# Timing of the deferred transposes that turn finished attention outputs into split left operands for the branch projections

A Trainium2 kernel in Tile, reviewed for correctness before it was run.

## The reference

~~~python
import jax, jax.numpy as jnp
from jax import lax
import numpy as np
D_MODEL = 2048
BATCH = 1
SEQ = 512
DEPTH = 1
CHUNK = 64
N_PREV = 8
N_BAND = N_PREV + 1
MEM_LEN = 256
HEAD_DIM = 128
W_A = 512
CONV_WIDTH = 3
H_B = 8
W_B = H_B * HEAD_DIM
H_M = 4
W_M = H_M * HEAD_DIM
N_BRANCH = 3
MAX_REL = 256
EPS = 1e-6
SPLIT_SIZES = (W_A, W_A, W_A, W_A,
               W_B, W_B, W_B, W_B,
               W_M, W_M,
               D_MODEL, D_MODEL, D_MODEL)
N_IN = sum(SPLIT_SIZES)
kernel_name = "hybrid_gated_conv_chunkattn_memory"
def rms_norm(x, g):
    xf = x.astype(jnp.float32)
    y = xf * lax.rsqrt(jnp.mean(xf * xf, axis=-1, keepdims=True) + EPS)
    return (y * g.astype(jnp.float32)).astype(x.dtype)
def short_conv_mixer(b, c, xin, conv_w):
    u = c * xin
    s = u.shape[1]
    up = jnp.pad(u, ((0, 0), (CONV_WIDTH - 1, 0), (0, 0)))
    y = up[:, 0:s] * conv_w[0]
    for tap in range(1, CONV_WIDTH):
        y = y + up[:, tap:tap + s] * conv_w[tap]
    return b * y
def relative_bias(rel_table):
    j = jnp.arange(N_BAND, dtype=jnp.int32)[:, None, None]
    iq = jnp.arange(CHUNK, dtype=jnp.int32)[None, :, None]
    ik = jnp.arange(CHUNK, dtype=jnp.int32)[None, None, :]
    rel = (N_PREV - j) * CHUNK + iq - ik
    idx = jnp.clip(rel, -MAX_REL, MAX_REL) + MAX_REL
    bias = rel_table[idx]
    return jnp.transpose(bias, (3, 1, 0, 2))[:, None]
def chunk_band_attention(q, k, v, q_g, k_g, rel_table):
    bsz, s, h, dh = q.shape
    nc = s // CHUNK
    q = rms_norm(q, q_g) * (dh ** -0.5)
    k = rms_norm(k, k_g)
    qc = q.reshape(bsz, nc, CHUNK, h, dh)
    pad = ((0, 0), (N_PREV, 0), (0, 0), (0, 0), (0, 0))
    kp = jnp.pad(k.reshape(bsz, nc, CHUNK, h, dh), pad)
    vp = jnp.pad(v.reshape(bsz, nc, CHUNK, h, dh), pad)
    scores = jnp.stack([jnp.einsum('bnqhd,bnkhd->bhnqk', qc, kp[:, j:j + nc])
                        for j in range(N_BAND)], axis=4).astype(jnp.float32)
    scores = scores + relative_bias(rel_table).astype(jnp.float32)
    valid = (jnp.arange(nc)[:, None] - N_PREV + jnp.arange(N_BAND)[None, :]) >= 0
    scores = jnp.where(valid.reshape(1, 1, nc, 1, N_BAND, 1), scores, -1e30)
    p = jax.nn.softmax(scores.reshape(bsz, h, nc, CHUNK, N_BAND * CHUNK), axis=-1)
    p = p.reshape(bsz, h, nc, CHUNK, N_BAND, CHUNK).astype(v.dtype)
    out = jnp.einsum('bhnqk,bnkhd->bnqhd', p[:, :, :, :, 0], vp[:, 0:nc])
    for j in range(1, N_BAND):
        out = out + jnp.einsum('bhnqk,bnkhd->bnqhd', p[:, :, :, :, j], vp[:, j:j + nc])
    return out.reshape(bsz, s, h * dh)
def memory_attention(q, mk, mv, q_g, k_g):
    bsz, s, h, dh = q.shape
    q = rms_norm(q, q_g) * (dh ** -0.5)
    mk = rms_norm(mk, k_g)
    sc = jnp.einsum('bshd,bmhd->bhsm', q, mk).astype(jnp.float32)
    p = jax.nn.softmax(sc, axis=-1).astype(mv.dtype)
    return jnp.einsum('bhsm,bmhd->bshd', p, mv).reshape(bsz, s, h * dh)
def setup_inputs(seed: int = 0) -> dict:
    key = jax.random.key(seed)
    ks = jax.random.split(key, 20)
    f32 = jnp.float32
    nrm = lambda k, shape, scale: jax.random.normal(k, shape, f32) * scale
    return {
        "x": nrm(ks[0], (BATCH, SEQ, D_MODEL), 1.0),
        "mem": nrm(ks[1], (BATCH, MEM_LEN, D_MODEL), 1.0),
        "norm_g": 1.0 + nrm(ks[2], (DEPTH, D_MODEL), 0.02),
        "w_in": nrm(ks[3], (DEPTH, D_MODEL, N_IN), D_MODEL ** -0.5),
        "b_gate": nrm(ks[4], (DEPTH, N_BRANCH, D_MODEL), 0.02),
        "conv_w": nrm(ks[5], (DEPTH, CONV_WIDTH, W_A), CONV_WIDTH ** -0.5),
        "q_norm_g": 1.0 + nrm(ks[6], (DEPTH, HEAD_DIM), 0.02),
        "k_norm_g": 1.0 + nrm(ks[7], (DEPTH, HEAD_DIM), 0.02),
        "rel_table": nrm(ks[8], (DEPTH, 2 * MAX_REL + 1, H_B), 0.5),
        "mem_norm_g": 1.0 + nrm(ks[9], (DEPTH, D_MODEL), 0.02),
        "w_mem_kv": nrm(ks[10], (DEPTH, D_MODEL, 2 * W_M), D_MODEL ** -0.5),
        "mq_norm_g": 1.0 + nrm(ks[11], (DEPTH, HEAD_DIM), 0.02),
        "mk_norm_g": 1.0 + nrm(ks[12], (DEPTH, HEAD_DIM), 0.02),
        "w_branch_a": nrm(ks[13], (DEPTH, W_A, D_MODEL), W_A ** -0.5),
        "w_branch_b": nrm(ks[14], (DEPTH, W_B, D_MODEL), W_B ** -0.5),
        "w_branch_m": nrm(ks[15], (DEPTH, W_M, D_MODEL), W_M ** -0.5),
        "w_out": nrm(ks[16], (DEPTH, D_MODEL, D_MODEL), (2.0 * DEPTH * D_MODEL) ** -0.5),
    }
def reference(x, mem, norm_g, w_in, b_gate, conv_w, q_norm_g, k_norm_g, rel_table,
              mem_norm_g, w_mem_kv, mq_norm_g, mk_norm_g, w_branch_a, w_branch_b,
              w_branch_m, w_out):
    bsz, s, _ = x.shape
    offsets = np.cumsum(SPLIT_SIZES)[:-1].tolist()
    for l in range(DEPTH):
        h = rms_norm(x, norm_g[l])
        proj = h @ w_in[l]
        (a_b, a_c, a_x, a_z, q, k, v, b_z, mq, m_z,
         g_a, g_b, g_m) = jnp.split(proj, offsets, axis=-1)
        ya = short_conv_mixer(a_b, a_c, a_x, conv_w[l]) * jax.nn.silu(a_z)
        ya = ya @ w_branch_a[l]
        yb = chunk_band_attention(q.reshape(bsz, s, H_B, HEAD_DIM),
                                  k.reshape(bsz, s, H_B, HEAD_DIM),
                                  v.reshape(bsz, s, H_B, HEAD_DIM),
                                  q_norm_g[l], k_norm_g[l], rel_table[l])
        yb = (yb * jax.nn.silu(b_z)) @ w_branch_b[l]
        mkv = rms_norm(mem, mem_norm_g[l]) @ w_mem_kv[l]
        mk, mv = jnp.split(mkv, 2, axis=-1)
        ym = memory_attention(mq.reshape(bsz, s, H_M, HEAD_DIM),
                              mk.reshape(bsz, MEM_LEN, H_M, HEAD_DIM),
                              mv.reshape(bsz, MEM_LEN, H_M, HEAD_DIM),
                              mq_norm_g[l], mk_norm_g[l])
        ym = (ym * jax.nn.silu(m_z)) @ w_branch_m[l]
        merged = (jax.nn.sigmoid(g_a + b_gate[l, 0]) * ya
                  + jax.nn.sigmoid(g_b + b_gate[l, 1]) * yb
                  + jax.nn.sigmoid(g_m + b_gate[l, 2]) * ym)
        x = x + merged @ w_out[l]
    return x
_drawn_inputs = setup_inputs
def setup_inputs(seed=0):
    import zlib
    import numpy as np
    out = dict(_drawn_inputs(seed))
    spreads = {}
    factors = {'norm_g': 5.846,
     'b_gate': 8.0,
     'q_norm_g': 64.0,
     'k_norm_g': 64.0,
     'rel_table': 35.968,
     'mem_norm_g': 64.0,
     'mq_norm_g': 64.0,
     'mk_norm_g': 64.0}
    for name, (base, spread) in spreads.items():
        noise = np.random.default_rng([zlib.crc32(name.encode()), seed]).standard_normal(out[name].shape)
        drawn = base * np.exp(spread * noise) if base else spread * noise
        out[name] = __import__('jax').numpy.asarray(drawn.astype(out[name].dtype))
    for name, factor in factors.items():
        out[name] = (out[name] * factor).astype(out[name].dtype)
    return out
~~~

## The kernel before

This version read memory that it had not written, or went out of bounds:

~~~text
RuntimeError: Attempt to read data for sbuf tensor ym_hi_9477 (id: 1568) accessed memory that's potentially conflicting with
  - v0_8025 (line 75, id: 1235)
~~~

~~~python
import heapq
from contextlib import ExitStack
import numpy as np
import concourse.bass as bass
import concourse.tile as tile
from concourse import mybir
from concourse.masks import make_identity
from concourse._compat import with_exitstack
F32 = mybir.dt.float32
F32R = mybir.dt.float32r
AF = mybir.ActivationFunctionType
ALU = mybir.AluOpType
AX = mybir.AxisListType
PSUM = bass.MemoryType.PSUM
P = 128
D = 2048
S = 512
MEM = 256
NK = D // P
NT = S // P
NMT = MEM // P
DH = 128
HB = 8
HM = 4
KB = 2
EPS = 1e-6
NEG = -1.0e30
ZLEN = 639
A_B, A_C, A_X, A_Z = 0, 512, 1024, 1536
C_Q, C_K, C_V, C_BZ = 2048, 3072, 4096, 5120
C_MQ, C_MZ = 6144, 6656
G_A, G_B, G_M = 7168, 9216, 11264
class Engine:
    def __init__(self, tc, engine):
        self.tc, self.engine, self.last = tc, engine, None
    def __getattr__(self, op):
        def call(*args, **kwargs):
            ins = getattr(self.engine, op)(*args, **kwargs)
            if self.last is not None:
                dep = mybir.DependencyInfo(mybir.DependencyClass.NoSync, mybir.DependencyReason.DATA)
                self.tc.add_manual_dep(ins.ins, self.last, dep, reason="in order")
            self.last = ins.ins.name
            return ins
        return call
class Step:
    def __init__(self, mm, split=None):
        self.mm, self.split = mm, split
        self.loads, self.adds, self.post = [], [], []
@with_exitstack
def trunk_layer(ctx: ExitStack, tc, x, mem, gx, gm, w_in, w_kv, bg, cw, hg, relz, w_a, w_b, w_m, w_o, out):
    nc = tc.nc
    PE, ACT, DVE = Engine(tc, nc.tensor), Engine(tc, nc.scalar), Engine(tc, nc.vector)
    POOL, SP = Engine(tc, nc.gpsimd), Engine(tc, nc.sync)
    cst = ctx.enter_context(tc.tile_pool(name="cst", bufs=1))
    big = ctx.enter_context(tc.tile_pool(name="big", bufs=1))
    ring = ctx.enter_context(tc.tile_pool(name="ring", bufs=12))
    wst = ctx.enter_context(tc.tile_pool(name="wst", bufs=3))
    cel = ctx.enter_context(tc.tile_pool(name="cel", bufs=12))
    two = ctx.enter_context(tc.tile_pool(name="two", bufs=2))
    sml = ctx.enter_context(tc.tile_pool(name="sml", bufs=3))
    psp = ctx.enter_context(tc.tile_pool(name="psp", bufs=8, space=PSUM))
    dram = ctx.enter_context(tc.tile_pool(name="dram", bufs=1, space=bass.MemoryType.DRAM))
    ident = cst.tile([P, P], F32, name="ident")
    make_identity(nc, ident)
    mhalf = cst.tile([P, 8], F32, name="mhalf")
    DVE.memset(mhalf, -0.5)
    gm_sb = cst.tile([P, NK], F32, name="gm_sb")
    gx_sb = cst.tile([P, NK], F32, name="gx_sb")
    cw_sb = cst.tile([P, 3, 4], F32, name="cw_sb")
    hg_sb = cst.tile([P, 4], F32, name="hg_sb")
    qg = cst.tile([P, 4], F32, name="qg")
    junk = cst.tile([P, S], F32, name="junk")
    rm = [cst.tile([P, 1], F32, name=f"rm{t}") for t in range(NMT)]
    def slot(i, name, shape=(P, 4, S), dtype=F32):
        return big.tile(list(shape), dtype, tag=f"s{i}", name=name)
    def cell(name, shape=(P, S)):
        return cel.tile(list(shape), F32, tag="c", name=name)
    def raw_tile(name, shape=(P, KB, S)):
        return ring.tile(list(shape), F32, tag="raw", name=name)
    def bank(name, shape=(P, S)):
        return psp.tile(list(shape), F32, tag="ps", name=name)
    steps, later, todo, at = [], [], [], {}
    clock, seq, budget = [0], [0], [0.0]
    LOAD, SPLIT, TASK = 6, 2, 1.35
    def after(n, fn):
        seq[0] += 1
        heapq.heappush(later, (clock[0] + n, seq[0], fn))
    def at_step(i, fn):
        at.setdefault(i, []).append(fn)
    def task(cost, fn):
        todo.append((cost, fn))
    def run_steps():
        for i in range(-LOAD, len(steps)):
            clock[0] = i
            if i + LOAD < len(steps):
                for fn in steps[i + LOAD].loads:
                    fn()
            if i >= 0:
                for fn in steps[i].adds:
                    fn()
            if 0 <= i + SPLIT < len(steps) and steps[i + SPLIT].split:
                steps[i + SPLIT].split()
            if i >= 0:
                steps[i].mm()
                for fn in steps[i].post:
                    fn()
            for fn in at.pop(i, []):
                fn()
            while later and later[0][0] <= i:
                heapq.heappop(later)[2]()
            budget[0] = min(budget[0] + TASK, TASK)
            while todo and budget[0] > 0:
                cost, fn = todo.pop(0)
                budget[0] -= cost
                fn()
        flush()
    def flush():
        while later or todo:
            if later:
                clock[0] = max(clock[0], later[0][0])
                heapq.heappop(later)[2]()
            else:
                todo.pop(0)[1]()
    def rstd_of(ss, n, scale, name, r=None):
        v = sml.tile([P, n], F32, tag="rv", name=f"v_{name}")
        DVE.tensor_scalar(v, ss, scale, EPS, ALU.mult, ALU.add)
        if r is None:
            r = sml.tile([P, n], F32, tag="rr", name=f"r_{name}")
        POOL.tensor_tensor(r, v, mhalf[:, :n], op=ALU.pow)
        t = sml.tile([P, n], F32, tag="rt", name=f"t_{name}")
        DVE.tensor_mul(t, r, r)
        DVE.tensor_mul(t, t, v)
        DVE.tensor_scalar(t, t, -0.5, 1.5, ALU.mult, ALU.add)
        DVE.tensor_mul(r, r, t)
        return r
    def squares(xt, name):
        ss4 = sml.tile([P, 4], F32, tag="ss4", name=f"ss4_{name}")
        for j in range(4):
            ACT.activation(junk, xt[:, j, :], AF.Square, accum_out=ss4[:, j:j + 1])
        return ss4
    def row_rstd(ss4, name, r=None):
        ss = sml.tile([P, 1], F32, tag="ss", name=f"ss_{name}")
        DVE.tensor_reduce(ss, ss4, axis=AX.X, op=ALU.add)
        return rstd_of(ss, 1, 1.0 / D, name, r)
    def split(hi, lo, f):
        ACT.copy(hi, f)
        DVE.tensor_tensor(lo, f, hi.bitcast(F32), op=ALU.subtract)
    def split_w(raw, name):
        hi = wst.tile([P, KB, S], F32R, tag="whi", name=f"whi_{name}")
        lo = wst.tile([P, KB, S], F32R, tag="wlo", name=f"wlo_{name}")
        split(hi, lo, raw)
        return hi, lo
    def load(src, name):
        raw = raw_tile(f"raw_{name}")
        SP.dma_start(raw, src.rearrange("(k p) n -> p k n", p=P))
        return raw
    def products(banks, w, acts, first, last, cont=False):
        whi, wlo = w
        for kk in range(KB):
            for t, ps in enumerate(banks):
                hi, lo = acts(kk, t)
                for i, (l, r) in enumerate(((hi, whi), (hi, wlo), (lo, whi))):
                    PE.matmul(ps, l, r[:, kk, :], start=first and kk == 0 and i == 0,
                              stop=last and kk == KB - 1 and i == 2, skip_group_check=cont)
    def slab(name, src, nk, act, nt, done):
        state = {}
        n = nk // KB
        for c in range(n):
            def do_load(c=c):
                state["raw", c] = load(src[c * KB * P:(c + 1) * KB * P, :], f"{name}_{c}")
            def do_split(c=c):
                state["w", c] = split_w(state["raw", c], f"{name}_{c}")
            def mm(c=c):
                if c == 0:
                    state["ps"] = [bank(f"ps_{name}_{t}") for t in range(nt)]
                products(state["ps"], state["w", c], lambda kk, t: act(c * KB + kk, t), c == 0, c == n - 1)
            st = Step(mm, do_split)
            st.loads.append(do_load)
            if c == n - 1:
                st.post.append(lambda: [done(t, state["ps"][t]) for t in range(nt)])
            steps.append(st)
    ORDER = ("P1", "P5", "P6", "P3", "P7", "P2", "P4")
    LEFT = {"P1": "A11", "P5": "S1", "P6": "S2", "P3": "S4", "P7": "S3", "P2": "A12", "P4": "A22"}
    def pair(name, left, w, done, bias=None):
        n = NK // 2 // KB
        s0 = len(steps)
        raw, ps, cs, st8 = {}, {}, {}, {}
        def loader(b, kh, nh, c):
            def fn():
                raw[b, c] = load(w(kh, nh, c), f"{name}_{b}{c}")
            return fn
        def sub(dst, a, b, c):
            return lambda: DVE.tensor_tensor(raw[dst, c], raw[a, c], raw[b, c], op=ALU.subtract)
        source = {"P1": "11", "P5": "11", "P6": "11", "P3": "22", "P7": "12", "P2": "21", "P4": "21"}
        key = {"P1": "X", "P5": "Z", "P6": "Y", "P3": "Z", "P7": "Y", "P2": "V", "P4": "Y"}
        def bias_of(i):
            return st8["bias"][:, i, :]
        def evac(p):
            b = ps[key[p]]
            new = lambda what: [cell(f"{what}_{name}{t}") for t in range(2)]
            if p == "P1":
                if bias is None:
                    cs["a"] = cs["b"] = new("pa")
                    for t in range(2):
                        ACT.copy(cs["a"][t], b[t])
                else:
                    cs["a"], cs["b"] = new("pa"), new("pb")
                    for t in range(2):
                        DVE.tensor_tensor(cs["a"][t], b[t], bias_of(0), op=ALU.add)
                        DVE.tensor_tensor(cs["b"][t], b[t], bias_of(1), op=ALU.add)
            if p == "P5":
                cs["f"] = new("pf")
                for t in range(2):
                    DVE.tensor_tensor(cs["f"][t], b[t], cs["b"][t], op=ALU.add)
            if p == "P6":
                cs["e"] = new("pe") if bias is None else cs["b"]
                for t in range(2):
                    DVE.tensor_tensor(cs["e"][t], b[t], cs["b"][t], op=ALU.add)
            if p == "P3":
                for t in range(2):
                    DVE.tensor_tensor(cs["e"][t], b[t], cs["e"][t], op=ALU.add)
                done(1, 0, cs["e"])
            if p == "P7":
                for t in range(2):
                    DVE.tensor_tensor(cs["f"][t], b[t], cs["f"][t], op=ALU.add)
                done(1, 2, cs["f"])
            if p == "P2":
                cs["g"] = new("pg")
                for t in range(2):
                    DVE.tensor_tensor(cs["g"][t], b[t], cs["a"][t], op=ALU.add)
                done(0, 0, cs["g"])
            if p == "P4":
                for t in range(2):
                    DVE.tensor_tensor(cs["a"][t], b[t], cs["a"][t], op=ALU.add)
                done(0, 2, cs["a"])
        for p in ORDER:
            for c in range(n):
                def do_split(p=p, c=c):
                    st8["w", p, c] = split_w(raw[source[p], c], f"{name}_{p}_{c}")
                def mm(p=p, c=c):
                    k = key[p]
                    if k not in ps:
                        ps[k] = [bank(f"ps{k}_{name}_{t}") for t in range(2)]
                    hi, lo = left(LEFT[p])
                    opens = p in ("P1", "P5", "P6", "P2")
                    def acts(kk, t):
                        kt, ts = c * KB + kk, slice(t * P, (t + 1) * P)
                        return hi[:, kt, ts], lo[:, kt, ts]
                    products(ps[k], st8["w", p, c], acts, opens and c == 0, c == n - 1, not opens)
                st = Step(mm, do_split)
                if c == n - 1:
                    st.post.append(lambda p=p: evac(p))
                steps.append(st)
        for c in range(n):
            steps[s0 + c].loads.append(loader("11", 0, 0, c))
            steps[s0 + 1 + c].loads.append(loader("12", 0, 1, c))
            steps[s0 + 7 + c].loads.append(loader("22", 1, 1, c))
            steps[s0 + 19 + c].loads.append(loader("21", 1, 0, c))
            steps[s0 + c].adds.append(sub("11", "12", "11", c))
            steps[s0 + 5 + c].adds.append(sub("11", "22", "11", c))
            steps[s0 + (10, 12, 14, 16)[c]].adds.append(sub("12", "22", "12", c))
            steps[s0 + (20, 21, 22, 24)[c]].adds.append(sub("21", "21", "11", c))
        if bias is not None:
            def load_bias():
                st8["bias"] = bias()
            steps[s0].loads.append(load_bias)
    S_OF = {"A11": (0, 1), "S1": (2, 3), "S2": (4, 5), "S4": (6, 7), "S3": (8, 9), "A12": (10, 11), "A22": (12, 13)}
    def piece(dst, src, t, j):
        SP.dma_start(dst[:, j, :], src[t * P:(t + 1) * P, j * S:(j + 1) * S])
    SP.dma_start(gm_sb, gm)
    mraw = [slot(t, f"mem{t}") for t in range(NMT)]
    xraw = [slot((13, 9, 8, 6)[t], f"x{t}") for t in range(NT)]
    mT = []
    def first_loads(j):
        for t in range(NMT):
            piece(mraw[t], mem, t, j)
    first_loads(0)
    def mem_piece(t, k4):
        if not mT:
            for i in range(4):
                mT.append(slot((4, 5, 10, 11)[i], f"mT{i}", (P, 8, MEM), F32R))
        pt = bank(f"pt_mem{t}_{k4}", (P, 4, P))
        for j in range(4):
            PE.transpose(pt[:, j, :], mraw[t][:, k4, j * P:(j + 1) * P], ident)
        hs = cell(f"hs_mem{t}_{k4}", (P, 4, P))
        DVE.tensor_tensor(hs, pt, gm_sb[:, 4 * k4:4 * k4 + 4].unsqueeze(2).broadcast_to([P, 4, P]), op=ALU.mult)
        i, j, ts = k4 // 2, (k4 % 2) * 4, slice(t * P, (t + 1) * P)
        hi, lo = mT[i][:, j:j + 4, ts], mT[2 + i][:, j:j + 4, ts]
        ACT.copy(hi, hs)
        POOL.tensor_tensor(lo, hs, hi.bitcast(F32), op=ALU.subtract)
    def mem_rstd(t):
        row_rstd(squares(mraw[t], f"mem{t}"), f"mem{t}", rm[t])
    def act_mem(k, t):
        ts = slice(t * P, (t + 1) * P)
        return mT[k // 8][:, k % 8, ts], mT[2 + k // 8][:, k % 8, ts]
    def heads_out(name, cells, t0, gcol, dst):
        st = {}
        n = len(cells)
        def sq(i, h2):
            if "ss" not in st:
                st["ss"] = sml.tile([P, 8], F32, tag="ss8", name=f"ss_{name}{t0}")
            for h in (2 * h2, 2 * h2 + 1):
                ACT.activation(junk[:, :DH], cells[i][:, h * DH:(h + 1) * DH], AF.Square,
                               accum_out=st["ss"][:, 4 * i + h:4 * i + h + 1])
        def rstd():
            st["r"] = rstd_of(st["ss"][:, :4 * n], 4 * n, 1.0 / DH, f"{name}{t0}")
        def scale(i):
            for h in range(4):
                hs = cells[i][:, h * DH:(h + 1) * DH]
                ACT.mul(hs, hs, st["r"][:, 4 * i + h:4 * i + h + 1])
        def turn(i):
            pt = bank(f"pq_{name}{t0 + i}", (P, 4, P))
            for h in range(4):
                PE.transpose(pt[:, h, :], cells[i][:, h * DH:(h + 1) * DH], ident)
            qt = cell(f"qt_{name}{t0 + i}", (P, 4, P))
            ACT.mul(qt, pt, gcol)
            after(2, lambda: SP.dma_start(dst(t0 + i), qt))
        for i in range(n):
            task(0.9, lambda i=i: sq(i, 0))
            task(0.9, lambda i=i: sq(i, 1))
        task(2.7, rstd)
        for i in range(n):
            task(1.1, lambda i=i: scale(i))
        for i in range(n):
            task(1.0, lambda i=i: turn(i))
    mk_d = dram.tile([P, HM, MEM], F32, name="mk_d")
    mv_d = dram.tile([P, NMT, S], F32, name="mv_d")
    mk_c = []
    def kv_steps():
        st = {"ps": {}}
        for c in range(NK // KB):
            for half in range(2):
                def do_load(c=c, half=half):
                    st["raw", c, half] = load(w_kv[c * KB * P:(c + 1) * KB * P, half * S:(half + 1) * S], f"kv{half}_{c}")
                def do_split(c=c, half=half):
                    st["w", c, half] = split_w(st["raw", c, half], f"kv{half}_{c}")
                def mm(c=c, half=half):
                    if c == 0:
                        st["ps"][half] = [bank(f"ps_kv{half}_{t}") for t in range(NMT)]
                    products(st["ps"][half], st["w", c, half], lambda kk, t: act_mem(c * KB + kk, t),
                             c == 0, c == NK // KB - 1)
                s = Step(mm, do_split)
                s.loads.append(do_load)
                if c == NK // KB - 1:
                    def post(half=half):
                        cells = []
                        for t in range(NMT):
                            kv = cell(f"kv{half}_{t}")
                            ACT.mul(kv, st["ps"][half][t], rm[t])
                            cells.append(kv)
                            if half:
                                after(2, lambda t=t, kv=kv: SP.dma_start(mv_d[:, t, :], kv))
                        if not half:
                            heads_out("mk", cells, 0, hg_sb[:, 3:4], lambda t: mk_d[:, :, t * P:(t + 1) * P])
                    s.post.append(post)
                steps.append(s)
    kv_steps()
    for j in range(1, 4):
        steps[j - 1].loads.append(lambda j=j: first_loads(j))
    steps[3].loads.append(lambda: [SP.dma_start(d, s) for d, s in ((gx_sb, gx), (hg_sb, hg), (cw_sb, cw))])
    for i in range(16):
        steps[4 + 3 * i // 4].loads.append(lambda i=i: piece(xraw[i // 4], x, i // 4, i % 4))
    for k4 in range(4):
        at_step(-3 if k4 == 0 else 2 * k4 - 2, lambda k4=k4: [mem_piece(t, k4) for t in range(NMT)])
        if k4 == 0:
            at_step(-3, lambda: None)
    for t in range(NMT):
        at_step(8 + t, lambda t=t: mem_rstd(t))
    at_step(5, lambda: DVE.tensor_scalar_mul(qg, hg_sb, float(DH) ** -0.5))
    class Blocks:
        def __init__(self, pre, slots, place):
            self.pre, self.slots, self.place, self.at, self.part = pre, slots, place, {}, {}
        def f(self, key, i):
            if key == (1, 1):
                if key not in self.part:
                    self.part[key] = [two.tile([P, 4, MEM], F32, tag="b", name=f"{self.pre}f_11{j}") for j in range(2)]
                return self.part[key][i]
            if key not in self.part:
                name = self.pre + "f_" + "".join(map(str, key))
                self.part[key] = slot(self.place[key], name, (P, 8, MEM))
            return self.part[key][:, 4 * i:4 * i + 4, :]
        def split(self, b, i, key):
            if b not in self.at:
                self.at[b] = [slot(n, f"{self.pre}{b}_{w}", (P, 8, MEM), F32R)
                              for n, w in zip(self.slots[b], ("hi", "lo"))]
            rows = slice(4 * i, 4 * i + 4)
            split(self.at[b][0][:, rows, :], self.at[b][1][:, rows, :], self.f(key, i))
        def combine(self, d, a, b, op, i):
            DVE.tensor_tensor(self.f(d, i), self.f(a, i), self.f(b, i), op=op)
        def do(self, what, i):
            if what == "s1":
                self.combine("S12", (0, 1), (1, 1), ALU.add, i)
            elif what == "s2":
                self.combine("S12", "S12", (0, 0), ALU.subtract, i)
            elif what == "s4":
                self.combine("S4", (1, 0), "S12", ALU.subtract, i)
            elif what == "s3":
                self.combine((0, 1), (0, 0), (0, 1), ALU.subtract, i)
            else:
                key = {"A11": (0, 0), "S1": "S12", "S2": "S12", "S4": "S4", "S3": (0, 1), "A12": (1, 0), "A22": (1, 1)}
                self.split(what, i, key[what])
        def left(self, b):
            return self.at[b]
    H = Blocks("h", S_OF, {(0, 0): 12, (0, 1): 13, (1, 0): 7, "S12": 9, "S4": 8})
    def x_norm(t):
        r = row_rstd(squares(xraw[t], f"x{t}"), f"x{t}")
        for j in range(4):
            if j % 2:
                ACT.mul(xraw[t][:, j, :], xraw[t][:, j, :], r)
            else:
                DVE.tensor_scalar_mul(xraw[t][:, j, :], xraw[t][:, j, :], r)
    def x_turn(t, k4):
        pt = bank(f"pt_x{t}_{k4}", (P, 4, P))
        for j in range(4):
            PE.transpose(pt[:, j, :], xraw[t][:, k4, j * P:(j + 1) * P], ident)
        DVE.tensor_tensor(H.f((k4 // 2, t // 2), k4 % 2)[:, :, (t % 2) * P:(t % 2 + 1) * P], pt,
                          gx_sb[:, 4 * k4:4 * k4 + 4].unsqueeze(2).broadcast_to([P, 4, P]), op=ALU.mult)
    for t in range(NT):
        b = 6 + 3 * t
        at_step(b, lambda t=t: x_norm(t))
        at_step(b + 1, lambda t=t: [x_turn(t, 0), x_turn(t, 1)])
        at_step(b + 2, lambda t=t: [x_turn(t, 2), x_turn(t, 3)])
    for i in range(2):
        for n, what in ((12 + i, "A11"), (17, "s1"), (17, "S1"), (19, "s2"), (20, "s4"), (21, "S2"), (22 + i, "S4"),
                        (23, "s3"), (24 + i, "S3"), (18 + i, "A12"), (29 + i, "A22")):
            at_step(n, lambda i=i, what=what: H.do(what, i))
    def w_pair(src, c0, c1=None):
        cols = (c0, c0 + S if c1 is None else c1)
        def w(kh, nh, c):
            r = (kh * NK // 2 + c * KB) * P
            return src[r:r + KB * P, cols[nh]:cols[nh] + S]
        return w
    q_d = dram.tile([P, HB, S], F32, name="q_d")
    k_d = dram.tile([P, HB, S], F32, name="k_d")
    v_d = dram.tile([P, NT, 2 * S], F32, name="v_d")
    z_d = dram.tile([P, NT, 2 * S], F32, name="z_d")
    mq_d = dram.tile([P, HM, S], F32, name="mq_d")
    mz_d = dram.tile([P, NT, S], F32, name="mz_d")
    y_d = dram.tile([P, 4, S], F32, name="y_d")
    wt_d = dram.tile([P, 4, S], F32, name="wt_d")
    g_d = [dram.tile([P, NT, D], F32, name=f"g_d{b}") for b in "abm"]
    def spill(dst, cells, t0, n=2):
        for i, c in enumerate(cells):
            after(n, lambda i=i, c=c: SP.dma_start(dst(t0 + i), c))
    def qk_done(name, gcol, d):
        def done(half, t0, cells):
            heads_out(f"{name}{half}", cells, t0, gcol, lambda t: d[:, 4 * half:4 * half + 4, t * P:(t + 1) * P])
        return done
    def silu(c, name):
        sg = cell(f"sg_{name}")
        ACT.activation(sg, c, AF.Sigmoid)
        DVE.tensor_mul(c, c, sg)
    def v_done(half, t0, cells):
        spill(lambda t: v_d[:, t, half * S:(half + 1) * S], cells, t0)
    def silu_out(cells, t0, dst, name):
        for i, c in enumerate(cells):
            task(0.7, lambda i=i, c=c: [silu(c, name), after(2, lambda: SP.dma_start(dst(t0 + i), c))])
    def bz_done(half, t0, cells):
        silu_out(cells, t0, lambda t: z_d[:, t, half * S:(half + 1) * S], "bz")
    def mqz_done(half, t0, cells):
        if half:
            silu_out(cells, t0, lambda t: mz_d[:, t, :], "mz")
        else:
            heads_out("mq", cells, t0, qg[:, 2:3], lambda t: mq_d[:, :, t * P:(t + 1) * P])
    pair("q", H.left, w_pair(w_in, C_Q), qk_done("q", qg[:, 0:1], q_d))
    pair("k", H.left, w_pair(w_in, C_K), qk_done("k", hg_sb[:, 1:2], k_d))
    pair("v", H.left, w_pair(w_in, C_V), v_done)
    kept, uT = {}, []
    def turned(c, name, put):
        pt = bank(f"pt_{name}", (P, 4, P))
        for j in range(4):
            PE.transpose(pt[:, j, :], c[:, j * P:(j + 1) * P], ident)
        put(pt)
    def conv():
        for j in range(4):
            u = uT[j // 2][:, j % 2, :]
            y = cell(f"cv{j}")
            ACT.mul(y, u, cw_sb[:, 2, j:j + 1])
            DVE.scalar_tensor_tensor(y[:, 1:], u[:, :S - 1], cw_sb[:, 1, j:j + 1], y[:, 1:], ALU.mult, ALU.add)
            DVE.scalar_tensor_tensor(y[:, 2:], u[:, :S - 2], cw_sb[:, 0, j:j + 1], y[:, 2:], ALU.mult, ALU.add)
            after(3, lambda j=j, y=y: SP.dma_start(y_d[:, j, :], y))
    def u_turn(t, c):
        if not uT:
            uT.extend(two.tile([P, 2, S], F32, tag="b", name=f"uT{i}") for i in range(2))
        def put(pt):
            for i in range(2):
                ACT.copy(uT[i][:, :, t * P:(t + 1) * P], pt[:, 2 * i:2 * i + 2, :])
        turned(c, f"u{t}", put)
        if t == NT - 1:
            task(1.5, conv)
    def cx_done(half, t0, cells):
        for i, c in enumerate(cells):
            t = t0 + i
            if half:
                kept["x", t] = c
            else:
                def go(t=t, c=c):
                    DVE.tensor_mul(c, c, kept["x", t])
                    task(0.8, lambda: u_turn(t, c))
                task(0.1, go)
    def w_turn(t, c):
        def put(pt):
            wt = cell(f"wt{t}", (P, 4, P))
            ACT.copy(wt, pt)
            after(2, lambda: SP.dma_start(wt_d[:, :, t * P:(t + 1) * P], wt))
        turned(c, f"w{t}", put)
    def bz_conv_done(half, t0, cells):
        for i, c in enumerate(cells):
            t = t0 + i
            if half:
                kept["z", t] = c
                task(0.7, lambda c=c: silu(c, "az"))
            else:
                def go(t=t, c=c):
                    DVE.tensor_mul(c, c, kept["z", t])
                    task(0.8, lambda: w_turn(t, c))
                task(0.1, go)
    pair("cx", H.left, w_pair(w_in, A_C, A_X), cx_done)
    pair("bz", H.left, w_pair(w_in, C_BZ), bz_done)
    pair("mqz", H.left, w_pair(w_in, C_MQ), mqz_done)
    pair("az", H.left, w_pair(w_in, A_B, A_Z), bz_conv_done)
    def gate_pair(br, i, gc):
        bi = "abm".index(br)
        def bias():
            b = two.tile([P, 2, S], F32, tag="b", name=f"bg_{br}{i}")
            row = bg[bi:bi + 1, i * 2 * S:(i + 1) * 2 * S]
            SP.dma_start(b, row.broadcast_to([P, 2 * S]).rearrange("p (a n) -> p a n", a=2))
            return b
        def done(half, t0, cells):
            for k, c in enumerate(cells):
                task(0.7, lambda k=k, c=c: [
                    ACT.activation(c, c, AF.Sigmoid),
                    after(1, lambda: SP.dma_start(g_d[bi][:, t0 + k, (2 * i + half) * S:(2 * i + half + 1) * S], c))])
        pair(f"g{br}{i}", H.left, w_pair(w_in, gc + 2 * S * i), done, bias)
    for br, gc in (("a", G_A), ("b", G_B), ("m", G_M)):
        for i in range(2):
            gate_pair(br, i, gc)
    n_h = len(steps)
    att = {}
    LAG_T, LAG_V = 2, 4
    def fetch(i, name, src, shape):
        att[name] = slot(i, name, shape)
        SP.dma_start(att[name], src)
    def fetches():
        for g in range(2):
            s = 4 * g
            hs, cs = slice(4 * g, 4 * g + 4), slice(g * S, (g + 1) * S)
            yield (s, f"q{g}", q_d[:, hs, :], (P, 4, S))
            yield (s + 1, f"k{g}", k_d[:, hs, :], (P, 4, S))
            yield (s + 2, f"v{g}", v_d[:, :, cs], (P, NT, S))
            yield (s + 3, f"z{g}", z_d[:, :, cs], (P, NT, S))
        yield (8, "mq", mq_d[:, :, :], (P, 4, S))
        yield (9, "mk", mk_d[:, :, :], (P, 4, MEM))
        yield (10, "mv", mv_d[:, :, :], (P, NMT, S))
        yield (11, "mz", mz_d[:, :, :], (P, NT, S))
    for i, args in enumerate(fetches()):
        at_step(n_h - 24 + (0, 0, 4, 4, 8, 8, 12, 12, 16, 16, 20, 20)[i], lambda args=args: fetch(*args))
    def bias_of(h):
        bias = cell(f"bias{h}")
        skew = dram.tile([P, ZLEN], F32, tag="skew", name=f"skew{h}", bufs=2)
        SP.dma_start(skew, relz[h:h + 1, :].broadcast_to([P, ZLEN]))
        SP.dma_start(bias, bass.AP(tensor=skew.tensor, offset=skew.offset + 127, ap=[[ZLEN - 1, P], [1, S]]))
        DVE.memset(bias[0:64, S - 64:], NEG)
        return bias
    units = [("b", h, t) for h in range(HB) for t in range(NT)] + [("m", h, t) for h in range(HM) for t in range(NT)]
    live = {}
    bias_h = {}
    def operands(kind, h):
        g, j = h // 4, h % 4
        if kind == "b":
            return att[f"q{g}"][:, j, :], att[f"k{g}"][:, j, :], att[f"v{g}"], att[f"z{g}"]
        return att["mq"][:, j, :], att["mk"][:, j, :], att["mv"], att["mz"]
    def scores(u):
        kind, h, t = units[u]
        n = (t + 1) * P if kind == "b" else MEM
        qT, kT, _, _ = operands(kind, h)
        ps = bank(f"psc_{kind}{u}")
        PE.matmul(ps[:, :n], qT[:, t * P:(t + 1) * P], kT[:, :n], start=True, stop=True)
        p = cell(f"p_{kind}{u}")
        nm = sml.tile([P, 1], F32, tag="nm", name=f"nm{u}")
        rs = sml.tile([P, 1], F32, tag="rs", name=f"rs{u}")
        if kind == "b":
            DVE.tensor_tensor_reduce(p[:, :n], ps[:, :n], bias_h[h][:, S - n:], -1.0, 3.0e38, ALU.add, ALU.min, nm)
            ACT.activation(p[:, :n], p[:, :n], AF.Exp, bias=nm, scale=-1.0, accum_out=rs)
        else:
            DVE.tensor_reduce(nm, ps[:, :n], axis=AX.X, op=ALU.max, negate=True)
            ACT.activation(p[:, :n], ps[:, :n], AF.Exp, bias=nm, accum_out=rs)
        live[u] = {"p": p, "rs": rs, "n": n}
    def turn(u):
        kind, h, t = units[u]
        L = live[u]
        ri = sml.tile([P, 1], F32, tag="ri", name=f"ri{u}", bufs=6)
        DVE.reciprocal(ri, L["rs"])
        pt = bank(f"ptp_{kind}{u}")
        for kt in range(L["n"] // P):
            PE.transpose(pt[:, kt * P:(kt + 1) * P], L["p"][:, kt * P:(kt + 1) * P], ident)
        pT = cell(f"pT_{kind}{u}")
        ACT.copy(pT[:, :L["n"]], pt[:, :L["n"]])
        L.update(ri=ri, pT=pT)
    def values(u):
        kind, h, t = units[u]
        L, j = live.pop(u), h % 4
        _, _, v, z = operands(kind, h)
        js, nt = slice(j * DH, (j + 1) * DH), L["n"] // P
        po = bank(f"po_{kind}{u}", (P, DH))
        for kt in range(nt):
            PE.matmul(po, L["pT"][:, kt * P:(kt + 1) * P], v[:, kt, js], start=(kt == 0), stop=(kt == nt - 1))
        DVE.scalar_tensor_tensor(z[:, t, js], po, L["ri"], z[:, t, js], ALU.mult, ALU.mult)
    ysp = {}
    def y_turn(name, z, t, a, b):
        if name not in ysp:
            ysp[name] = (slot(a, f"{name}_hi", dtype=F32R), slot(b, f"{name}_lo", dtype=F32R))
        pt = bank(f"pt_{name}{t}", (P, 4, P))
        for j in range(4):
            PE.transpose(pt[:, j, :], z[:, t, j * DH:(j + 1) * DH], ident)
        ts = slice(t * P, (t + 1) * P)
        hi, lo = ysp[name][0][:, :, ts], ysp[name][1][:, :, ts]
        ACT.copy(hi, pt)
        DVE.tensor_tensor(lo, pt, hi.bitcast(F32), op=ALU.subtract)
    def att_step(u):
        def mm():
            if u < len(units):
                kind, h, t = units[u]
                if kind == "b" and t == 0:
                    for k in ((0, 1) if h == 0 else (h + 1,)):
                        if k < HB:
                            bias_h[k] = bias_of(k)
                scores(u)
            if 0 <= u - LAG_T < len(units):
                turn(u - LAG_T)
            if 0 <= u - LAG_V < len(units):
                values(u - LAG_V)
        return mm
    ends = {16: ("yb0", "z0", 12, 13), 32: ("yb1", "z1", 0, 1), 48: ("ym", "mz", 2, 3)}
    for u in range(len(units) + LAG_V):
        st = Step(att_step(u))
        e = u - LAG_V + 1
        if e in ends:
            name, z, a, b = ends[e]
            st.post.append(lambda name=name, z=z, a=a, b=b: [
                after(1 + t, lambda t=t: y_turn(name, att[z], t, a, b)) for t in range(NT)])
        steps.append(st)
    def ya_of():
        ysp["ya"] = (slot(4, "ya_hi", dtype=F32R), slot(5, "ya_lo", dtype=F32R))
        for i in range(2):
            a, b = raw_tile(f"yT{i}"), raw_tile(f"wT{i}")
            SP.dma_start(a, y_d[:, 2 * i:2 * i + 2, :])
            SP.dma_start(b, wt_d[:, 2 * i:2 * i + 2, :])
            def go(i=i, a=a, b=b):
                DVE.tensor_mul(a, a, b)
                split(ysp["ya"][0][:, 2 * i:2 * i + 2, :], ysp["ya"][1][:, 2 * i:2 * i + 2, :], a)
            after(6 + 2 * i, go)
    at_step(n_h + 40, ya_of)
    def act_y(names):
        def act(k, t):
            hi, lo = ysp[names[k // 4]]
            ts = slice(t * P, (t + 1) * P)
            return hi[:, k % 4, ts], lo[:, k % 4, ts]
        return act
    mg = {}
    M_SLOT = (6, 7, 8, 9)
    def branch(br, n, src, nk, names, first, end):
        bi = "abm".index(br)
        ns = slice(n * S, (n + 1) * S)
        g = {}
        s0 = len(steps)
        def get_g():
            for t in range(NT):
                g[t] = cell(f"g_{br}{n}_{t}")
                SP.dma_start(g[t], g_d[bi][:, t, ns])
        def done(t, ps):
            if first:
                if t == 0:
                    mg[n] = slot(M_SLOT[n], f"mg{n}")
                DVE.tensor_tensor(mg[n][:, t, :], ps, g[t], op=ALU.mult)
                return
            DVE.tensor_tensor(g[t], ps, g[t], op=ALU.mult)
            DVE.tensor_tensor(mg[n][:, t, :], mg[n][:, t, :], g[t], op=ALU.add)
            if end is not None:
                after(1, lambda: end(n, t))
        slab(f"w{br}{n}", src[:, ns], nk, act_y(names), NT, done)
        steps[s0 + 1].loads.append(get_g)
    M = Blocks("m", {"A11": (4, 5), "S1": (0, 1), "S2": (12, 13), "S4": (2, 3), "S3": (10, 7), "A12": (9, 8),
                     "A22": (6, 11)}, {(0, 0): 10, (0, 1): 11, (1, 0): 6, "S12": 7, "S4": 8})
    def m_turn(n, t):
        pt = bank(f"pt_m{n}_{t}", (P, 4, P))
        for j in range(4):
            PE.transpose(pt[:, j, :], mg[n][:, t, j * P:(j + 1) * P], ident)
        ACT.copy(M.f((n // 2, t // 2), n % 2)[:, :, (t % 2) * P:(t % 2 + 1) * P], pt)
    n_c = len(steps)
    for n in range(4):
        branch("a", n, w_a, 4, ("ya",), True, None)
        branch("m", n, w_m, HM, ("ym",), False, None)
        branch("b", n, w_b, HB, ("yb0", "yb1"), False, m_turn)
    n_o = len(steps)
    for n, what, i in ((-7, "A11", 0), (-6, "A11", 1), (-2, "s1", 0), (1, "S1", 0), (1, "s1", 1), (1, "S1", 1),
                       (3, "s2", 0), (3, "s2", 1), (4, "s4", 0), (4, "S2", 0), (5, "s4", 1), (5, "S2", 1),
                       (7, "S4", 0), (8, "S4", 1), (10, "s3", 0), (10, "s3", 1), (11, "S3", 0), (12, "S3", 1),
                       (14, "A12", 0), (15, "A12", 1), (18, "A22", 0), (19, "A22", 1)):
        at_step(n_o + n, lambda what=what, i=i: M.do(what, i))
    def out_pair(i):
        xs = {}
        def done(half, t0, cells):
            ns = slice((2 * i + half) * S, (2 * i + half + 1) * S)
            for k, c in enumerate(cells):
                ts = slice((t0 + k) * P, (t0 + k + 1) * P)
                xr = xs.pop((half, t0 + k))
                DVE.tensor_tensor(c, c, xr, op=ALU.add)
                SP.dma_start(out[ts, ns], c)
        def get_x(half, t0):
            ns = slice((2 * i + half) * S, (2 * i + half + 1) * S)
            for t in (t0, t0 + 1):
                xs[half, t] = cell(f"xr{i}")
                SP.dma_start(xs[half, t], x[t * P:(t + 1) * P, ns])
        s0 = len(steps)
        pair(f"o{i}", M.left, w_pair(w_o, 2 * S * i), done)
        for n, args in ((15, (1, 0)), (19, (1, 2)), (23, (0, 0)), (27, (0, 2))):
            steps[s0 + n].loads.append(lambda args=args: get_x(*args))
    for i in range(2):
        out_pair(i)
    run_steps()
def kernel(x, mem, norm_g, w_in, b_gate, conv_w, q_norm_g, k_norm_g, rel_table,
           mem_norm_g, w_mem_kv, mq_norm_g, mk_norm_g, w_branch_a, w_branch_b, w_branch_m, w_out):
    import concourse.bacc as bacc
    from concourse.bass_utils import run_bass_kernel_spmd as run
    def cols(v, n):
        return np.ascontiguousarray(np.asarray(v).reshape(n, P).T)
    rev = np.asarray(rel_table)[0, ::-1, :].T
    relz = np.concatenate([np.repeat(rev[:, :1], 255, axis=1), rev[:, :384]], axis=1)
    ins = {
        "x": np.asarray(x)[0],
        "mem": np.asarray(mem)[0],
        "gx": cols(norm_g, NK),
        "gm": cols(mem_norm_g, NK),
        "w_in": np.asarray(w_in)[0],
        "w_kv": np.asarray(w_mem_kv)[0],
        "bg": np.asarray(b_gate)[0],
        "cw": np.asarray(conv_w)[0].reshape(3, 4, P).transpose(2, 0, 1),
        "hg": np.stack([np.asarray(g)[0] for g in (q_norm_g, k_norm_g, mq_norm_g, mk_norm_g)], axis=1),
        "relz": relz,
        "w_a": np.asarray(w_branch_a)[0],
        "w_b": np.asarray(w_branch_b)[0],
        "w_m": np.asarray(w_branch_m)[0],
        "w_o": np.asarray(w_out)[0],
    }
    nc = bacc.Bacc("TRN2", target_bir_lowering=False, num_devices=1, dynamic_dma_scratch_size=2048)
    arrays, args = {}, []
    for name, a in ins.items():
        a = np.ascontiguousarray(a)
        arrays[f"in_{name}"] = a
        args.append(nc.dram_tensor(f"in_{name}", a.shape, mybir.dt.from_np(a.dtype), kind="ExternalInput").ap())
    args.append(nc.dram_tensor("out_y", (S, D), F32, kind="ExternalOutput").ap())
    with tile.TileContext(nc) as tc:
        trunk_layer(tc, *args)
    r = run(nc, [arrays], core_ids=[0])
    return r.results[0]["out_y"].reshape(1, S, D)
~~~

## The change

After each group of attention heads finishes, four `y_turn` calls transpose the gated result and split it into hi and lo float32r parts. The branch slabs then use these parts as their stationary operands. The change queues the four turns two per step instead of one per step, so the memory-attention operand is complete before the first `w_m` product reads it. Slots, operands and arithmetic stay the same.

~~~diff
--- before.py
+++ after.py
@@ -637,9 +637,9 @@
         e = u - LAG_V + 1
         if e in ends:
             name, z, a, b = ends[e]
             st.post.append(lambda name=name, z=z, a=a, b=b: [
-                after(1 + t, lambda t=t: y_turn(name, att[z], t, a, b)) for t in range(NT)])
+                after(1 + t // 2, lambda t=t: y_turn(name, att[z], t, a, b)) for t in range(NT)])
         steps.append(st)
     def ya_of():
         ysp["ya"] = (slot(4, "ya_hi", dtype=F32R), slot(5, "ya_lo", dtype=F32R))
         for i in range(2):
~~~

## The check

The check is the build for the chip, then a run in the instruction-level simulator with its race detector on. The run must end, and the outputs must be finite and agree with the reference within bounds. The ways it can end:

A. it passes
B. a data race: two accesses to the same memory (SBUF, PSUM or DRAM) that nothing orders, a PSUM bank conflict among them
C. a semaphore race: a wait that different increments can meet, or an increment or clear that is not ordered with a wait and can change what the wait sees
D. deadlock or hang: instructions wait on each other for ever, whether the build finds the cycle, the simulator stops, or the run times out
E. NaN or inf turns up in an output or on the way
F. wrong values: finite, but they differ from the reference by more than the check allows
G. a read of memory that was never written or still holds another tile's data, or an access out of bounds
H. the build refuses the kernel: no space, an operand or instruction that the hardware rules do not allow, or a check of the builder such as low-precision accumulation
I. the chip stops the program with an error

## The review, before the run

**The reported fault.** There are 48 units and `LAG_V = 4`, so attention takes 52 steps and `n_c = n_h + 52`. The `ym` entry (`e = 48`) fires at `u = 51`, in the post of step `n_c - 1`. `run_steps` drains `later` after `steps[i].mm()`.
- With `after(1 + t, ...)` the turns ran at the ends of steps `n_c` to `n_c+3`.
- Branch "a" takes two steps (`nk = 4`, `KB = 2`), so branch "m" first multiplies at `n_c+2`. It reads every `t` of `ym_hi` there.
- Row blocks 2 and 3 were then still bytes of `v0` in slot 2, which is the reported conflict.
- With `1 + t // 2`, t = 0,1 run at the end of `n_c` and t = 2,3 at the end of `n_c+1`. Each call writes all four `j` of its row block, so hi and lo are complete one step boundary before the read. Tile then sees write before read and orders it.

**The source of the turns.** `values(47)` updates `att["mz"]` in the mm of `n_c-1`, before any turn. For `yb0`, unit 15 ends at step 19 and the turns run at 20 and 21. For `yb1`, unit 31 ends at 35 and the turns run at 36 and 37.

**PSUM.** Step `n_c` opens four `ps_wa0` banks that stay live to the post of `n_c+1`. Each turn takes one bank and frees it after the ACT copy and the DVE subtract. Code order never needs more than 5 of 8 live, and any wait is on earlier instructions. No cycle.

**Single-buffer slots not yet reached by the earlier run** (branch n takes steps `n_c+8n` to `+7`; `n_o = n_c+32`):
- 4,5: `ya` is last read at `n_o-7`; `A11` is written after that mm.
- 0,1: `yb1` is last read at `n_o-1`; `S1` at `n_o+1`.
- 12,13: `yb0` is last read before `n_o`; `S2` at `n_o+4`.
- 2,3: `ym` is last read at `n_o-5`; `S4` at `n_o+7`.
- 11: `mz` is last read at `n_c+1`; merged block (0,1) at `n_c+8`; `A22` lo at `n_o+18`, after `S3` at +12.
- 10: `mv`, then (0,0), last read by `s3` at +10; `S3` hi at +11.
- 6: `mg0` is read at `n_c+8`; (1,0) at `n_c+24`; `A22` hi at +18, after `A12` at +15.
- 7: `mg1` is read at `n_c+16`; `S12` from `n_o-2`, last read at +5; `S3` lo at +11.
- 8,9: `mg2`, then the `S4` sum, last read at +8; `mg3` is read at `n_o`; `A12` at +14.

**Operands ready in time.** `m_turn(3, t)` runs at the end of `n_o`, before `s1` i=1 at +1. The output pair needs S1 at +4, S2 at +8, S4 at +12, S3 at +16, A12 at +20 and A22 at +24. Their splits finish at +1, +5, +8, +12, +15 and +19. Safe.

**Cells.** Loading `g_b` for n+1 briefly wants 16 of 12 cells. Its DMAs wait for the post of the same step, whose weights were loaded earlier on SP. No cycle, and the change does not touch this.

**Weight ring.** The in-place `sub` calls fall between the right splits, for example T4 for c=3 at +24 with its split at +25. `wst` needs three buffers and has three.

**PSUM accumulation.** P3, P7 and P4 continue banks with `start=False` after a read. The Trainium skill's PSUM page allows a synchronised mid-group read. Z, Y and V give the four Winograd blocks correctly.

**Layout.** The relative-bias index is 511 - rel, which matches `relz`, and the 64-row mask is correct. Convolution taps, gate biases per half, residual rows and `m_turn` indices agree with the reference.

**Least trusted place.** Numerics: norm gains of 64 give scores of order 4096, so the three-term float32r products plus Winograd sums must keep roughly 1e-6 relative error. Near ties in the softmax are rare, and scores use plain F32. The earlier failure left final values unverified.

Chances: A 0.79, B 0.02, C 0.01, D 0.03, E 0.01, F 0.08, G 0.04, H 0.01, I 0.01.

Forecast: A.

## The result

The version passed the check. It also gave the right result on a Trainium2 chip.

## Why

**What the earlier run decides.** The earlier version stopped with `ym_hi_9477` read over bytes of `v0_8025`. Slot 2 holds `v0` (`yield (s + 2, f"v{g}", ...)` with s = 0) and later `ym_hi` (`48: ("ym", "mz", 2, 3)`). The tile takes the slot at its first write. From then on, any row block not yet written still carries the bytes of `v0`.

**Step count.** There are 32 + 16 = 48 units and `LAG_V = 4`, so attention has 52 steps and `n_c = n_h + 52`. `e = u - LAG_V + 1` reaches 48 at u = 51, in the post of step `n_c - 1`. `after(n, fn)` runs at the end of step `clock + n`, after that step's `mm`.

Branch "a" has `nk = 4` and `KB = 2`, so it takes steps `n_c` and `n_c+1`. Branch "m" first multiplies at `n_c+2` and loops over all four `t`.
- Before, `1 + t` put t = 2 at the end of `n_c+2` and t = 3 at the end of `n_c+3`, both after that `mm`.
- Now, `1 + t // 2` puts t = 0,1 at the end of `n_c` and t = 2,3 at the end of `n_c+1`.

In `products`, t = 0 and 1 come first and `(hi, whi)` leads. The first bad read was therefore `ym_hi` at t = 2, which is the tile in the message. With every write ahead of the read in code order, Tile supplies the wait.

**Why the other two entries were never at risk.** `yb0` and `yb1` finish at attention steps 21 and 37. Branch "b" first reads `yb0` at `n_c+4` and `yb1` at `n_c+6`. The same formula was harmless there because many steps lay between.

**Source of the turns.** The last `DVE.scalar_tensor_tensor(z[:, t, js], ...)` for `mz` belongs to the `mm` of `n_c-1`. The earliest turn follows one step later, so bringing turns forward reads nothing unfinished.

**PSUM.** In step `n_c` four `ps_wa0` banks are open, and each turn adds one `pt` bank, out of 8. Within a turn, `ACT.copy(hi, pt)` and `DVE.tensor_tensor(lo, pt, hi.bitcast(F32), ...)` read the same bank. The second needs `hi`, so the two reads cannot overlap.

**Slot reuse after the old failure point.** The earlier run did not get past the first `w_m` products, so it said nothing about later steps. `ym` is last read at `n_o-5`, and `S4` takes slots 2 and 3 at `n_o+7`. `mz` is now last read at `n_c+1`, and merged block (0,1) takes slot 11 at `n_c+8`. These counts come from the code; the passing run met no conflict there.

**Cells.** At step `n_c+7` the load of the next `g_b` asks for four cells while 12 are held. In code order the waiting DMAs come first and the holder's last use, `done` in that step's post, comes after. The last weights that use needs were loaded at `n_c+1`, and nothing it needs comes from the waiting DMAs, so the wait ends.

**Small slips, not run.** `2 + t // 2` would put t = 2,3 back after the `mm` of `n_c+2` and bring back the same refused read. Moving branch "m" ahead of "a" would make even the new spacing too late.

**Not settled.** The result does not say how near the values lie to the bounds, nor what pairing the turns costs in time. No run isolates the margin left by the float32r splitting and the seven-product scheme.

## On a chip

The check counts an unordered meeting of two engines in one PSUM bank as a data race; on a chip, the Trainium skill's "PSUM — Partial Sum Buffer" page says, such a meeting ends in an error status and can give wrong data. Here the chip run gave the right result, and the code orders the two readers of `pt` through `hi`; that rests on the skill page, the code and the stated result.

## The review in hindsight

The review was right. The deciding step was the count "branch "m" first multiplies at `n_c+2`" set against "t = 2,3 at the end of `n_c+1`". It reproduced the old fault, down to slot 2 and `v0`, and showed that the new spacing closes it with one step boundary between the last write and the first read, and no further step of slack.

It then walked the slots that the earlier run had never reached, which was needed because the earlier error could have hidden a later one.

The weak spot is numerics. "must keep roughly 1e-6 relative error" and "Near ties in the softmax are rare" rest on no line of code and no worked bound; the run showed the outputs within bounds for its inputs, but it did not test these claims themselves.

It also passed over a smaller cell squeeze. At `n_c-1` the first `g_b` load asks for a thirteenth cell while the last `pT` is still held. That wait ends when `values(47)` in the same step reads `pT`, so the forecast did not depend on it.

## What to carry to other kernels

When work is deferred by a number of steps, count the step at which the last piece is written and the step at which the first consumer reads any piece, including whether the deferred work runs before or after that step's main body. One delay formula shared by several call sites must be checked at the site with the least slack, here the last group before the consumer. After a fix for a run that stopped early, check the later reuse of every single-buffer slot as well, because the stopped run had not reached it in the simulator.
